# A change to a kernel

A Trainium2 kernel in Tile. Each change is traced through the code before it is run; then its result is given, and at the end why.

## The inputs

From the reference program:

~~~python
D_MODEL = 1024
BATCH = 1
SEQ = 512
DEPTH = 1
DEC_BATCH = 1
DEC_SEQ = 32
PAST_LEN = 128
CHUNK = 64
PLE_DIM = 256
M_HEADS = 4
M_INNER = 2 * D_MODEL
M_HD = M_INNER // M_HEADS
CONV_W = 4
H_EXPAND = 128
H_WIDTH = D_MODEL
H_HEADS = H_WIDTH // H_EXPAND
IN_SIZES = (M_INNER, M_INNER, M_INNER, M_HEADS, M_HEADS, H_WIDTH, H_WIDTH, H_WIDTH, H_WIDTH, D_MODEL, D_MODEL)
N_IN = 3 * M_INNER + 2 * M_HEADS + 4 * H_WIDTH + 2 * D_MODEL
EPS = 1e-6
kernel_name = 'mlstm_hgrn2_gated_stream_step'
_drawn_inputs = setup_inputs
def setup_inputs(seed: int = 0) -> dict:
    key = jax.random.key(seed)
    ks = jax.random.split(key, 32)
    nrm = lambda k, s, sc: jax.random.normal(k, s, jnp.float32) * sc
    return {
        'x_prompt': nrm(ks[0], (BATCH, SEQ, D_MODEL), 1.0),
        'x_sample': nrm(ks[1], (DEC_BATCH, DEC_SEQ, D_MODEL), 1.0),
        'state_conv': nrm(ks[2], (DEPTH, DEC_BATCH, CONV_W - 1, M_INNER), 1.0),
        'state_mlstm_C': nrm(ks[3], (DEPTH, DEC_BATCH, M_HEADS, M_HD, M_HD), 0.05),
        'state_mlstm_n': nrm(ks[4], (DEPTH, DEC_BATCH, M_HEADS, M_HD), 0.05),
        'state_mlstm_m': nrm(ks[5], (DEPTH, DEC_BATCH, M_HEADS), 1.0),
        'state_hgrn': nrm(ks[6], (DEPTH, DEC_BATCH, H_HEADS, H_EXPAND, H_EXPAND), 0.1),
        'p_prompt': nrm(ks[7], (DEPTH, BATCH, SEQ, PLE_DIM), 1.0),
        'p_sample': nrm(ks[8], (DEPTH, DEC_BATCH, DEC_SEQ, PLE_DIM), 1.0),
        'norm_g': 1.0 + nrm(ks[9], (DEPTH, D_MODEL), 0.1),
        'w_in': nrm(ks[10], (DEPTH, D_MODEL, N_IN), D_MODEL ** -0.5),
        'b_ig': nrm(ks[11], (DEPTH, M_HEADS), 0.1),
        'b_fg': jnp.linspace(3.0, 6.0, M_HEADS)[None, :] + nrm(ks[12], (DEPTH, M_HEADS), 0.1),
        'conv_w': nrm(ks[13], (DEPTH, CONV_W, M_INNER), CONV_W ** -0.5),
        'conv_b': nrm(ks[14], (DEPTH, M_INNER), 0.02),
        'w_qm': nrm(ks[15], (DEPTH, M_HEADS, M_HD, M_HD), M_HD ** -0.5),
        'w_km': nrm(ks[16], (DEPTH, M_HEADS, M_HD, M_HD), M_HD ** -0.5),
        'mnorm_g': 1.0 + nrm(ks[17], (DEPTH, M_INNER), 0.1),
        'm_skip': 1.0 + nrm(ks[18], (DEPTH, M_INNER), 0.1),
        'w_brm': nrm(ks[19], (DEPTH, M_INNER, D_MODEL), M_INNER ** -0.5),
        'hgrn_lb': nrm(ks[20], (DEPTH + 1, H_WIDTH), 0.1),
        'hnorm_g': 1.0 + nrm(ks[21], (DEPTH, H_WIDTH), 0.1),
        'w_brh': nrm(ks[22], (DEPTH, H_WIDTH, D_MODEL), H_WIDTH ** -0.5),
        'w_out': nrm(ks[23], (DEPTH, D_MODEL, D_MODEL), D_MODEL ** -0.5),
        'w_ple': nrm(ks[24], (DEPTH, PLE_DIM, D_MODEL), PLE_DIM ** -0.5),
        'w_pg': nrm(ks[25], (DEPTH, D_MODEL, D_MODEL), D_MODEL ** -0.5),
        'final_g': 1.0 + nrm(ks[26], (D_MODEL,), 0.1),
    }
def setup_inputs(seed=0):
    import zlib
    import numpy as np
    out = dict(_drawn_inputs(seed))
    spreads = {}
    factors = {'state_hgrn': 8.0, 'm_skip': 3.442}
    for name, (base, spread) in spreads.items():
        noise = np.random.default_rng([zlib.crc32(name.encode()), seed]).standard_normal(out[name].shape)
        drawn = base * np.exp(spread * noise) if base else spread * noise
        out[name] = __import__('jax').numpy.asarray(drawn.astype(out[name].dtype))
    for name, factor in factors.items():
        out[name] = (out[name] * factor).astype(out[name].dtype)
    return out
~~~

## The kernel

This version passes the check below. Parts that the changes do not touch are left out, as marked.

~~~python
from contextlib import ExitStack, nullcontext
import numpy as np
import concourse.bass as bass
import concourse.tile as tile
from concourse import mybir
from concourse._compat import with_exitstack
F32 = mybir.dt.float32
F32R = mybir.dt.float32r
I32 = mybir.dt.int32
U8 = mybir.dt.uint8
AF = mybir.ActivationFunctionType
ALU = mybir.AluOpType
AX = mybir.AxisListType
P = 128
D = 1024
KD = D // P
NS = 32
NP = 512
T = NS + NP
TH = T // 2
MH = 4
HD = 512
KH = HD // P
HH = 8
NB = NP // P
VW = HD + 4
VH = VW // 2
EPS = 1e-6
NEG = -1e30
HB = NP // 2 + NS
LEVELS = (1, 2, 4, 8, 16, 32, 64)
GAP = 20
QUADS = P // NS
STEPS = (2, 3, 3, 3, 3, 3, 3)
SLOT = 550
NSLOT = 22
NEVAC = 12
WP = 512
NRAW = 8
NSUM = 5
LEAD = 3
NPIECE = 5
AHEAD = 3
SCRATCH = 1024
RAWAHEAD = 4
WQ = 256
BRCONV = 2
EARLY = 8
WARM = 8
U3AT = 1
LASTBR = 2
WSPLIT = 256
U5, U7, U4, U6 = range(4)
TAIL = (5, 4)
V_FG, V_CW, V_CB, V_MG, V_SK, V_LB, V_HG, V_CS, V_GV = 0, 8, 72, 88, 104, 120, 136, 144, 192
NV = 195
@with_exitstack
def hybrid_step(ctx: ExitStack, tc: tile.TileContext, a, o):
    nc = tc.nc
    V, S, G, PE = nc.vector, nc.scalar, nc.gpsimd, nc.tensor
    cp = ctx.enter_context(tc.tile_pool(name="cp", bufs=1))
    wp = ctx.enter_context(tc.tile_pool(name="wp", bufs=NPIECE))
    xp = ctx.enter_context(tc.tile_pool(name="xp", bufs=KD // 2))
    sp = ctx.enter_context(tc.tile_pool(name="sp", bufs=NSLOT))
    tp = ctx.enter_context(tc.tile_pool(name="tp", bufs=2))
    pa = ctx.enter_context(tc.tile_pool(name="pa", bufs=2, space=bass.MemoryType.PSUM))
    dr = ctx.enter_context(tc.tile_pool(name="dr", bufs=1, space=bass.MemoryType.DRAM))
    pd = ctx.enter_context(tc.tile_pool(name="pd", bufs=4, space=bass.MemoryType.PSUM))
    def slot(name, dt=F32):
        return sp.tile([P, SLOT], dt, tag="s", name=name)
    def eslot(name, dt=F32):
        return sp.tile([P, SLOT], dt, tag="e", name=name, bufs=NEVAC)
    def small(name, shape, dt=F32, bufs=2, tag=None):
        return tp.tile(shape, dt, tag=tag or name, name=name, bufs=bufs)
    def two(ap):
        return ap.rearrange("p (a b) -> p a b", a=2)
    def phalves(name):
        return [pd.tile([P, 512], F32, tag="h", name=f"{name}{b}") for b in range(2)]
    def half(b):
        return slice(b * TH, (b + 1) * TH)
    def paux(name):
        return pa.tile([P, 2, 512], F32, tag="a", name=name)
    def split(src, name):
        hi, lo = slot(name + "h", F32R), slot(name + "l", F32R)
        S.copy(hi[:, :T], src)
        V.tensor_tensor(lo[:, :T], src, hi[:, :T].bitcast(F32), ALU.subtract)
        return hi, lo
    def pair_tile(name, ring):
        t = xp.tile([P, 2 * T], F32R, tag=f"x{ring}", name=name)
        return t[:, :T], t[:, T:]
    def psplit(src, name, ring):
        hi, lo = pair_tile(name, ring)
        S.copy(hi, src)
        V.tensor_tensor(lo, src, hi.bitcast(F32), ALU.subtract)
        return hi, lo
    def raw_piece(src, name):
        raw = wp.tile([P, WP], F32, tag="wr", name=name, bufs=NRAW)
        nc.sync.dma_start(raw[:, : src.shape[-1]], src)
        return raw
    made = {}
    def split_piece(raw, name, cols=WP, chunk=WP, eng=V):
        hi = wp.tile([P, WP], F32R, tag="wh", name=name + "h")
        lo = wp.tile([P, WP], F32R, tag="wl", name=name + "l")
        for c in range(0, cols, chunk):
            c = slice(c, min(c + chunk, cols))
            high = S.copy(hi[:, c], raw[:, c])
            low = eng.tensor_tensor(lo[:, c], raw[:, c], hi[:, c].bitcast(F32), ALU.subtract)
        made[name] = high, low
        return hi, lo
    def weight(src, name, cols=1024, eng=V, chunk=WP):
        raws = [(raw_piece(src[:, c : min(c + WP, cols)], f"{name}r{c}"), min(WP, cols - c)) for c in range(0, cols, WP)]
        return [split_piece(r, f"{name}{i}", n, chunk, eng) for i, (r, n) in enumerate(raws)]
    def part(w, c, m, x):
        return w[c // WP][x][:, c % WP : c % WP + m]
# ... lines 115 to 128 left out
    def rsqrt(y, v, p, n, iters=3):
        t = small("rsq_t", [P, 8], I32)
        u = small("rsq_u", [P, 8])
        V.tensor_scalar(t[:p, :n], v.bitcast(I32), 1, None, ALU.logical_shift_right)
        V.tensor_scalar(y.bitcast(I32), t[:p, :n], -1, 0x5F3759DF, ALU.mult, ALU.add)
        for _ in range(iters):
            V.tensor_tensor(u[:p, :n], y, y, ALU.mult)
            V.scalar_tensor_tensor(u[:p, :n], u[:p, :n], -0.5, v, ALU.mult, ALU.mult)
            V.scalar_tensor_tensor(y, u[:p, :n], 1.5, y, ALU.add, ALU.mult)
    vec = cp.tile([P, NV], F32, name="vec")
    def pick(out, op, base, chan, step, keep, fill):
        G.memset(out, keep)
        G.affine_select(
            out=out, in_=out, compare_op=op, fill=fill, base=base, pattern=[[step, P]], channel_multiplier=chan
        )
    NF = 3
    xt, wf = [], []
    def load(k):
        t = eslot(f"x{k}")
        nc.sync.dma_start(t[:, : T + 1], a["xT"][k])
        xt.append(t)
        wf.append([raw_piece(a["w_first"][k], f"wf{k}r")])
# ... lines 151 to 155 left out
    ident = cp.tile([P, P], F32, name="ident")
    pick(ident, ALU.not_equal, 0, 1, -1, 0.0, 1.0)
    ones = cp.tile([P, 2], F32, name="ones")
    G.memset(ones, 1.0)
    zero4 = cp.tile([P, 4], F32, name="zero4")
    G.memset(zero4, 0.0)
    one4 = cp.tile([P, 4], F32, name="one4")
    G.memset(one4, 0.0)
    G.memset(one4[:, 0:1], 1.0)
    def vcol(i):
        return vec[:, i : i + 1]
# ... lines 167 to 184 left out
    def bcast(out, r, i, m):
        PE.matmul(out, r[:m, i : i + 1].to_broadcast([m, P]), ident[:m, :m], start=True, stop=True)
    def conv_tile(ft):
        ub = eslot(f"ub{ft}")
        G.tensor_copy(ub[:, 0:3], vec[:, V_CS + 3 * ft : V_CS + 3 * ft + 3])
        G.tensor_copy(ub[:, 35:38], zero4[:, 0:3])
        return ub
    def conv_parts(ub):
        return (
            ((ub[:, 3:35], slice(0, NS)), (ub[:, 38 : 38 + TH - NS], slice(NS, TH))),
            ((ub[:, 38 + TH - NS : 550], slice(0, TH)),),
        )
    def conv_in(ft, acc, raw):
        ub = conv_tile(ft)
        for b, places in enumerate(conv_parts(ub)):
            for d, c in places:
                if raw:
                    V.tensor_tensor(d, acc[b][:, c], rb[:, b * TH + c.start : b * TH + c.stop], ALU.mult)
                else:
                    S.copy(d, acc[b][:, c])
        return ub
    def conv_scale(ub):
        for d, c in ((slice(3, 35), slice(0, NS)), (slice(38, 550), slice(NS, T))):
            V.tensor_tensor(ub[:, d], ub[:, d], rb[:, c], ALU.mult)
# ... lines 209 to 211 left out
    def steps(both, w, ks, off=0, step=P, m=P):
        for k in ks:
            for j, (x, xx) in enumerate(((0, x0[k][0]), (0, x0[k][1]), (1, x0[k][0]))):
                for b in range(2):
                    PE.matmul(
                        both[b][:m, :TH],
                        part(w, off + k * step, m, x),
                        xx[:, half(b)],
                        start=(k == 0 and j == 0),
                        stop=(k == KD - 1 and j == 2),
                    )
    uo = cp.tile([P, 16, 2, 3], F32, name="uo")
    ya_d = dr.tile([KD, P, T], F32, name="ya_d")
    ya = []
    st8 = [dict(ub=[], cc=[], cs=[], vt=[], z=[]) for _ in range(MH)]
    cmask = cp.tile([P, P], F32, name="cmask")
    pick(cmask, ALU.is_ge, 0, -1, 1, 0.0, NEG)
    anti = cp.tile([P, P], F32, name="anti")
    pick(anti, ALU.not_equal, 1 - P, 1, 1, 0.0, 1.0)
    cmask3 = cp.tile([3 * NS, NS], F32, name="cmask3")
    vone = cp.tile([3 * NS, 4], F32, name="vone")
# ... lines 233 to 235 left out
    def masks():
        t = cp.tile([P, T], F32, tag="lm", name="lmask")
        u, n = t[:, :T].bitcast(U8), len(LEVELS) * HB
        return u[:, :n].rearrange("p (l t) -> p l t", l=len(LEVELS)), u[:, n : n + NS]
    one, other = half(0), half(1)
    def xf_sums(k):
        ring = f"x{int(k in (1, 2))}"
        h = xp.tile([P, 4, TH], F32R, tag=ring, name=f"xfh{k}")
        l = xp.tile([P, 4, TH], F32R, tag=ring, name=f"xfl{k}")
        u = cp.tile([P, T], F32, tag="lm", name=f"xu{k}")
        x11, x12 = u[:, one], u[:, other]
        x21, x22 = (tp.tile([P, TH], F32, tag="half", name=f"xv{k}{b}", bufs=3) for b in range(2))
# ... lines 248 to 265 left out
        def __init__(self, key, unit, cut, then):
            self.key, self.unit, self.cut, self.then = key, unit, cut, then
            self.ps = None
        def raws(self):
            return [(self.unit, 0), (self.unit, 1)]
        def blocks(self, times):
            return [
                (
                    times[i],
                    [(self.unit, i // 2)] if i % 2 == 0 else [],
                    self.prepare(i // 2) if i % 2 == 0 else None,
                    self.run(i),
                    [self.key] if i == 3 else [],
                )
                for i in range(4)
            ]
        def prepare(self, i):
            def make(raw):
                if i == 0:
                    self.w = []
                self.w.append(split_piece(raw[self.unit, i], f"wi{self.unit}{i}"))
            return make
# ... lines 288 to 307 left out
    def plain(t):
        return t, tuple(((t[:, b * TH : (b + 1) * TH], slice(0, TH)),) for b in range(2))
    class Two:
        def __init__(self, outs, early=False, apart=False):
            self.keys, (self.unit, self.other), self.dests, self.thens = zip(*outs)
            self.sums, self.w, self.t, self.late, self.early, self.apart = {}, {}, {}, None, early, apart
            self.grows, self.alone = early or apart, False
        def begin(self):
            a, b = self.unit, self.other
            for name, u, i in (("s1", b, 1), ("s3", a, 0)):
                t = self.sum_tile(name)
                nc.sync.dma_start(t, w_in[b][:, :WP])
                G.dma_start(t, w_in[u][:, i * WP : (i + 1) * WP], accum_op=ALU.add)
        def sum_tile(self, name):
            self.sums[name] = wp.tile([P, WP], F32, tag="wu", name=f"w{name}{self.unit}", bufs=NSUM)
            return self.sums[name]
# ... lines 324 to 346 left out
        def make(self, *forms):
            def go(raw):
                with tc.high_priority() if self.apart else nullcontext():
                    for form in forms:
                        if form not in self.w:
                            self.form(form, raw)
            return go
# ... lines 354 to 356 left out
            def add(t, x, y):
                V.tensor_tensor(t, x, y, ALU.add)
# ... lines 359 to 371 left out
        def moving(self, form, k):
            plain_ = {"a11": (0, 0), "a12": (1, 0), "s4": (1, 1)}
            if form in plain_:
                i, b = plain_[form]
                return tuple(x[:, b * TH : (b + 1) * TH] for x in xs[i * (KD // 2) + k])
            n = {"s2": U6, "s3": U7, "s1": U5, "a22": U4}[form]
            return tuple(x[:, n] for x in xf[k])
        def run(self, form, half, start, after):
            def go():
                if form == "a11":
# ... lines 382 to 399 left out
        def keep(self, name, ps):
            t = tp.tile([P, TH], F32, tag="half", name=f"{name}{self.unit}", bufs=3)
            with tc.high_priority():
                S.copy(t, ps)
                self.t[name] = t
        def put(self, i, b, ps, t, how):
            with tc.high_priority():
                for d, c in self.tiles[i][1][b]:
                    if how == "add":
                        V.tensor_tensor(d, ps[:, c], t[:, c], ALU.add)
                    elif how == "minus":
                        V.scalar_tensor_tensor(d, ps[:, c], -1.0, t[:, c], ALU.mult, ALU.subtract)
                    else:
                        S.mul(d, ps[:, c], -1.0)
        def after1(self, ps):
            self.keep("t1", ps)
        def after6(self, ps):
            self.keep("t16", ps)
        def after7(self, ps):
            self.keep("t167", ps)
            if self.late is not None:
                self.put(1, 1, self.late, self.t["t167"], "minus")
        def after2(self, ps):
            self.put(0, 0, ps, self.t["t1"], "add")
        def after5(self, ps):
            if "t167" in self.t:
                self.put(1, 1, ps, self.t["t167"], "minus")
            else:
                self.late = ps
        def after4(self, ps):
            self.put(1, 0, ps, None, "flip")
            self.thens[1](self.tiles[1][0])
        def after3(self, ps):
            self.put(0, 1, ps, self.t["t16"], "add")
            self.thens[0](self.tiles[0][0])
    def pair(what, f, unit, dest, then, early=False):
        return Two(
            [((what, f + i), unit + i, lambda f=f + i: dest(f), lambda t, f=f + i: then(f, t)) for i in range(2)],
            early,
        )
    ALONE, HEAD, NEXT, PAIR = (0, 1, 2, 3), (0, 3, 1, 6, 5, 9, 11), (0, 3, 5, 6, 8, 9, 11), (0, 1, 5, 4, 6, 9, 10)
    class Pump:
        def __init__(self, todo):
            self.done, self.when, self.behind, self.pairs, self.limit, self.todo = 0, {}, None, None, None, todo
            order, base = [], 0
            for n, e in enumerate(todo):
                last = todo[n - 1] if n else None
                if isinstance(e, One):
                    times, length = ALONE, 4
                elif not e.grows:
                    times, length = NEXT if isinstance(last, Two) else HEAD, 7
                else:
# ... lines 452 to 454 left out
                base += length
            first = self.ids = [x[1:3] for x in sorted(order, key=lambda x: x[:3])]
            self.begins = [(first.index((n, 0)) - LEAD, e) for n, e in enumerate(todo) if isinstance(e, Two) and e.early]
            if todo[-1].__class__ is Two:
                todo[-1].alone = True
            self.order = [b for *_, b in sorted(order, key=lambda x: x[:3])]
# ... lines 461 to 466 left out
        def prepare(self, upto):
            while self.made < min(upto, self.limit or len(self.order)):
                b = self.order[self.made]
                while self.begins and self.begins[0][0] <= self.made:
                    self.begins.pop(0)[1].begin()
                if b[1]:
# ... lines 473 to 476 left out
                if b[2]:
                    after = self.pairs if isinstance(self.todo[self.ids[self.made][0]], Two) and self.pairs else self.behind
                    with tc.issue_after(after.ins) if after is not None else nullcontext():
                        b[2](self.raw)
                self.made += 1
        def steps(self):
            for i, b in enumerate(self.order):
                self.prepare(i + 1 + AHEAD)
                yield from b[3]()
        def clear(self, n):
            while True:
                i = (self.done + n) // 2
                begun = {x for x, _ in self.ids[:i]} & {x for x, _ in self.ids[i:]}
                if (self.done + n) % 2 == 0 and len(begun) < 2:
                    return n
                n += 1
        def to(self, n):
            while self.done < n:
                next(self.rest, None)
                self.done += 1
        def run(self, chain):
            for n in chain:
                self.to(self.done + n)
        def end(self):
            for _ in self.rest:
                pass
    def conv_first(ft, ub):
        G.tensor_copy(uo[:, ft, 0, :], ub[:, 547:550])
        G.tensor_copy(uo[:, ft, 1, :], ub[:, 32:35])
        cv = slot(f"cv{ft}")
        S.activation(cv[:, :547], ub[:, :547], AF.Identity, scale=vcol(V_CW + 4 * ft), bias=vcol(V_CB + ft))
        return cv
    def conv_rest(ft, ub, cv):
        for j in range(1, 4):
            V.scalar_tensor_tensor(
                cv[:, :547], ub[:, j : j + 547], vcol(V_CW + 4 * ft + j), cv[:, :547], ALU.mult, ALU.add
            )
    def conv_silu(ft, cv):
        c = slot(f"c{ft}")
        S.activation(c[:, :NS], cv[:, :NS], AF.Silu)
        S.activation(c[:, NS:T], cv[:, 35:547], AF.Silu)
        return c
    def conv(h):
        t = st8[h]
        ft = h * KH + len(t["cc"])
        ub = t["ub"][len(t["cc"])]
        cv = conv_first(ft, ub)
        conv_rest(ft, ub, cv)
        c = conv_silu(ft, cv)
        t["cc"].append(c)
        t["cs"].append(split(c[:, :T], f"cs{ft}"))
    def fill(h):
        def value(f, t):
            st8[h]["vt"][f] = t
        def gate(f, t):
            act = S.activation(t[:, :T], t[:, :T], AF.Silu)
            st8[h]["z"][f] = (t, act)
        def gate_one(f, acc):
            z = eslot(f"z{h}{f}")
            for b in range(2):
                with tc.high_priority():
                    out = V.tensor_copy(z[:, b * TH : (b + 1) * TH], acc[b][:, :TH])
            st8[h].setdefault("copies", []).append(out)
            act = S.activation(z[:, :T], z[:, :T], AF.Silu)
            st8[h]["z"][f] = (z, act)
        def inner_tile(f):
            ub = conv_tile((h + 1) * KH + f)
            return ub, conv_parts(ub)
        def inner(f, ub):
            st8[h + 1]["ub"][f] = ub
            if f == 0:
                conv(h + 1)
        st8[h]["z"] = [None] * KH
        todo = []
        if h:
            st8[h]["vt"] = [None] * KH
            todo += [pair("v", f, 16 + h * KH + f, lambda f: plain(eslot(f"vt{h}{f}")), value) for f in (0, 2)]
            todo += [pair("z", f, 32 + h * KH + f, lambda f: plain(eslot(f"z{h}{f}")), gate) for f in (0, 2)]
        else:
            todo += [One(("z", f), 32 + f, TH, lambda acc, f=f: gate_one(f, acc)) for f in range(KH)]
# ... lines 557 to 560 left out
    def stage_gates(fg, ig):
        e, bl, *rr, m, em = (slot(f"row{i}")[:MH, :T] for i in range(KD))
        lf = wl = e
        nm = m
        ct = tp.tile([P, T + NS], F32, tag="bc", name="rst")
        rst = ct[:MH, :T]
        ct = tp.tile([P, T + NS], F32, tag="bc", name="d0")
        d0 = ct[:MH, :T]
        S.activation(fg, fg, AF.Identity, bias=gv[:, 1:2])
# ... lines 570 to 572 left out
        S.activation(e, e, AF.Ln, bias=1.0)
# ... lines 574 to 597 left out
        S.activation(em, em, AF.Exp, scale=-1.0)
# ... lines 599 to 603 left out
        nm_d = dr.tile([MH, T + NS], F32, name="nm_d")
# ... lines 605 to 616 left out
    def stage_cols(rr, wl, em, r3s):
        pc = paux("cols")
        srcs = [(rr[i], b) for i in range(NB) for b in range(NB - i)] + [(wl, b) for b in range(NB)] + [(em, b) for b in range(NB)]
        for i, (r, b) in enumerate(srcs):
# ... lines 621 to 623 left out
        col = cp.tile([P, 18, MH], F32, name="col")
        V.tensor_copy(col.rearrange("p a b -> p (a b)"), pc[:, 0, :72])
        cols = cp.tile([3 * NS, 3, MH], F32, name="cols")
# ... lines 627 to 632 left out
    def stage_decay(h):
        bc = tp.tile([P, T + NS], F32, tag="bc", name=f"bc{h}")
        nc.sync.dma_start(bc, nm_d[h : h + 1, :].to_broadcast([P, T + NS]))
        d01 = [slot(f"dm{h}0"), slot(f"dm{h}1")]
        d2 = slot(f"dm{h}2")
        dj = [d01[0][:, 0:512], d01[1][:, 0:384], d2[:, 0:256], d2[:, 256:384]]
        ds = d2[: 3 * NS, 384 : 384 + NS]
# ... lines 640 to 648 left out
        wi = cp.tile([P, NS], F32, name=f"wi{h}")
        G.tensor_copy(wi, bc[:, T : T + NS])
        st8[h].update(dj=dj, ds=ds, wi=wi, decayed=decayed)
    def triple(src, name, after=None):
        t = small(name, [P, KH, 3, NS], bufs=1)
        for f in range(KH):
            with tc.issue_after(after.ins) if after is not None else nullcontext():
                last = G.tensor_copy(t[:, f], src[f][:, :NS].rearrange("p (o t) -> p o t", o=1).to_broadcast([P, 3, NS]))
        return t.rearrange("p f o t -> p f (o t)"), last
    def stage_k(h):
        cs = st8[h]["cs"]
        kf, ks = [], []
        for u in range(2):
            w = st8[h].pop("wk", None) or weight(a["w_km"][h, u], f"wk{h}{u}", eng=V if h else G)
            for f in range(2):
                acc = dense(w, f * P, 256, P, cs, f"k{h}{u}{f}")
                t = eslot(f"kf{h}{u}{f}")
                for b in range(2):
                    read = S.mul(t[:, half(b)], acc[b], HD**-0.5)
                if u == 0:
                    first = read
                kf.append(t)
                kh, kl = slot(f"kh{h}{u}{f}", F32R), slot(f"kl{h}{u}{f}", F32R)
                S.copy(kh[:, :NP], t[:, NS:T])
                V.tensor_tensor(kl[:, :NP], t[:, NS:T], kh[:, :NP].bitcast(F32), ALU.subtract)
                ks.append((kh, kl))
        ksm, copied = triple(kf, "ksm")
        st8[h].update(kf=kf, ks=ks, ksm=ksm, copied=copied)
        return first
    def stage_q(h, u):
        t = st8[h]
        if u == 0:
            t.update(qs=[], qf=small("qf", [P, KH * NS]), qw=small("qw", [P, KH, NS]))
        with tc.high_priority() if u and not h else nullcontext():
            w = t.pop("wq", None) or weight(a["w_qm"][h, u], f"wq{h}{u}")
        for f in range(2):
            acc = dense(w, f * P, 256, P, t["cs"], f"q{h}{u}{f}")
            i = u * 2 + f
            qh, ql = [eslot(f"q{n}{h}{i}", F32R) for n in "hl"] if h else pair_tile(f"q{i}", 1)
            S.copy(t["qf"][:, i * NS : (i + 1) * NS], acc[0][:, :NS])
            for b in range(2):
                with tc.high_priority():
                    read = S.copy(qh[:, half(b)], acc[b])
                    low = V.tensor_tensor(ql[:, half(b)], acc[b], qh[:, half(b)].bitcast(F32), ALU.subtract)
            t["qs"].append((qh, ql))
        if u:
            with tc.issue_after(read.ins):
                S.activation(small("silu", [1, 2]), ident[:1, :2], AF.Silu)
        return low
    def stage_scores(h):
        dj, ds, wi, ks, ksm, qs, qf, qw = (st8[h][k] for k in ("dj", "ds", "wi", "ks", "ksm", "qs", "qf", "qw"))
        for i in range(KH):
            G.tensor_tensor(qw[:, i], qf[:, i * NS : (i + 1) * NS], wi, ALU.mult)
        sh2, sl2 = slot(f"sh2{h}", F32R), slot(f"sl2{h}", F32R)
        st = []
        for j in range(NB):
            pn = paux(f"sc{h}{j}")
            n = NP - j * P
            for f in range(KH):
                for i, (x, y) in enumerate(((0, 0), (0, 1), (1, 0))):
                    PE.matmul(
                        pn[:, 0, :n],
                        ks[f][x][:, j * P : (j + 1) * P],
                        qs[f][y][:, NS + j * P : T],
                        start=(f == 0 and i == 0),
                        stop=(f == KH - 1 and i == 2),
                    )
            with tc.high_priority():
                V.tensor_tensor(dj[j], pn[:, 0, :n], dj[j], ALU.mult)
            if j < 2:
                sh, sl = slot(f"sh{h}{j}", F32R)[:, :n], slot(f"sl{h}{j}", F32R)[:, :n]
            else:
                sh, sl = (x[:, (j - 2) * 256 : (j - 2) * 256 + n] for x in (sh2, sl2))
            with tc.high_priority():
                S.copy(sh, dj[j])
                low = V.tensor_tensor(sl, dj[j], sh.bitcast(F32), ALU.subtract)
            st.append((sh, sl))
        pn = paux(f"scs{h}")
        for f in range(KH):
            PE.matmul(
                pn[: 3 * NS, 0, :NS],
                ksm[:, f],
                qf[:, f * NS : (f + 1) * NS],
                start=(f == 0),
                stop=(f == KH - 1),
            )
        dss = small("dss", [3 * NS, NS], F32R)
        V.tensor_tensor(ds, pn[: 3 * NS, 0, :NS], ds, ALU.mult)
        V.tensor_copy(dss, ds)
        V.tensor_tensor(dss[2 * NS :], ds[2 * NS :], dss[2 * NS :].bitcast(F32), ALU.subtract)
        st8[h].update(st=st, dss=dss)
        return low
    def memory(h, f, kw, vv, pool=paux):
        pn = pool(f"C{h}{f}")
        pn = pn if isinstance(pn, list) else [pn[:, 0], pn[:, 1]]
        for b in range(NB):
            for j, (x, y) in enumerate(((0, 0), (0, 1), (1, 0))):
                for g in range(2):
                    PE.matmul(
                        pn[g][:, :VH],
                        kw[b][x][:, f * P : (f + 1) * P],
                        vv[b][y][:, g * VH : (g + 1) * VH],
                        start=(b == 0 and j == 0),
                        stop=(b == NB - 1 and j == 2),
                    )
            if b < NB - 1:
                yield
        co = eslot(f"Co{h}{f}")
        with tc.high_priority():
            for g in range(2):
                S.copy(co[:, g * VH : (g + 1) * VH], pn[g][:, :VH])
        nc.sync.dma_start(o["Cp"][h, f], co[:, :VW])
        yield
    kv_d = dr.tile([2 * NB, 2, P, VW], F32, name="kv_d")
    def mchain(h, pump):
        t = st8[h]
        kf, ksm, wi = t["kf"], t["ksm"], t["wi"]
        kw = []
        for b in range(NB):
            yield 4 if h else 1
            pt = paux(f"kt{h}{b}")
            for f in range(KH):
                PE.transpose(pt[:, 0, f * P : (f + 1) * P], kf[f][:, NS + b * P : NS + (b + 1) * P], ident)
            kh, kl = slot(f"kwh{h}{b}", F32R), slot(f"kwl{h}{b}", F32R)
            wc = col[:, 10 + b, h : h + 1]
            with tc.high_priority():
                S.mul(kh[:, :HD], pt[:, 0, :], wc)
                V.scalar_tensor_tensor(kl[:, :HD], pt[:, 0, :], wc, kh[:, :HD].bitcast(F32), ALU.mult, ALU.subtract)
            kw.append((kh, kl))
        yield 4 if h else 1
        pt = paux(f"kts{h}")
        for f in range(KH):
            PE.transpose(pt[: 3 * NS, 0, f * P : (f + 1) * P], ksm[:, f], ident)
        kws = small("kws", [3 * NS, HD], F32R, bufs=1)
        wc = cols[:, 1, h : h + 1]
        with tc.high_priority():
            S.mul(kws, pt[: 3 * NS, 0, :], wc)
            lo = slice(2 * NS, 3 * NS)
            V.scalar_tensor_tensor(kws[lo], pt[lo, 0, :], wc[lo], kws[lo].bitcast(F32), ALU.mult, ALU.subtract)
        c0 = [eslot(f"c0{h}{f}") for f in range(KH)]
        for f in range(KH):
            nc.sync.dma_start(c0[f][:, :VW], a["C0"][h, f])
        if h:
            yield max(0, max(pump.when["v", f] for f in range(KH)) - pump.done)
        vt = t["vt"]
        vv = []
        for b in range(NB):
            yield 1
            pt = paux(f"vt{h}{b}")
            for f in range(KH):
                PE.transpose(pt[:, 0, f * P : (f + 1) * P], vt[f][:, NS + b * P : NS + (b + 1) * P], ident)
            if b < 2:
                vhl = sp.tile([P, 2, SLOT], F32R, tag="d", name=f"vhl{h}{b}", bufs=2)
                vh, vl = vhl[:, 0], vhl[:, 1]
            else:
                vh, vl = slot(f"vh{h}{b}", F32R), slot(f"vl{h}{b}", F32R)
            with tc.high_priority():
                S.copy(vh[:, :HD], pt[:, 0, :])
                V.tensor_tensor(vl[:, :HD], pt[:, 0, :], vh[:, :HD].bitcast(F32), ALU.subtract)
            G.tensor_copy(vh[:, HD:VW], one4)
            G.tensor_copy(vl[:, HD:VW], zero4)
            vv.append((vh, vl))
        yield 1
        pt = paux(f"vts{h}")
        vsm, copied = triple(vt, "vsm", t["copied"])
        for f in range(KH):
            PE.transpose(pt[: 3 * NS, 0, f * P : (f + 1) * P], vsm[:, f], ident)
        vs = small("vs", [3 * NS, VW], F32R, bufs=1)
        with tc.high_priority():
            S.copy(vs[:, :HD], pt[: 3 * NS, 0, :])
        G.tensor_copy(vs[:, HD:VW], vone)
        lo = slice(NS, 2 * NS)
        with tc.high_priority():
            low = V.tensor_tensor(vs[lo, :HD], pt[lo, 0, :], vs[lo, :HD].bitcast(F32), ALU.subtract)
        if h == 0:
            with tc.issue_after(low.ins):
                for k in (1, 2):
                    xf[k] = xf_sums(k)
        yield 4
        def new_memory(f, g):
            pn = pd.tile([P, 512], F32, tag="h", name=f"Cs{h}{f}{g}")
            v = slice(g * VH, (g + 1) * VH)
            PE.matmul(pn[:, :VH], kws[:, f * P : (f + 1) * P], vs[:, v], start=True, stop=True)
            with tc.high_priority():
                V.scalar_tensor_tensor(c0[f][:, v], c0[f][:, v], wi[:, NS - 1 : NS], pn[:, :VH], ALU.mult, ALU.add)
            if g:
                nc.sync.dma_start(o["Cs"][h, f], c0[f][:, :VW])
        parts = [(f, g) for f in range(KH) for g in range(2)]
        st, dss, qw = (t[k] for k in ("st", "dss", "qw"))
        def sample():
            pn = paux(f"nm{h}{NB}")
            for g in range(2):
                v = slice(g * VH, (g + 1) * VH)
                for f in range(KH):
                    PE.matmul(pn[f * NS : (f + 1) * NS, g, :VH], qw[:, f], c0[f][:, v], start=True, stop=f > 0)
                PE.matmul(pn[:NS, g, :VH], dss, vs[:, v], start=False, stop=True)
            ysm = slot(f"y{h}{NB}")
            with tc.high_priority():
                S.copy(two(ysm[:, :VW]), pn[:, :, :VH])
                for f in range(1, KH):
                    yl = slot(f"yl{h}{f}")
                    S.copy(two(yl[:NS, :VW]), pn[f * NS : (f + 1) * NS, :, :VH])
                    V.tensor_tensor(ysm[:NS, :VW], ysm[:NS, :VW], yl[:NS, :VW], ALU.add)
            return ysm
        ysm = sample()
        if h == MH - 1:
            for b in range(NB):
                for i in range(2):
                    nc.sync.dma_start(kv_d[b, i, :, :HD], kw[b][i][:, :HD].bitcast(F32))
                    nc.sync.dma_start(kv_d[NB + b, i, :, :VW], vv[b][i][:, :VW].bitcast(F32))
        else:
            for f in range(KH):
                for _ in memory(h, f, kw, vv):
                    pass
                new_memory(*parts.pop(0))
        stt = small("stat", [P, NB + 1, 2])
        den = small("den", [P, NB + 1])
        emc = small("emc", [P, NB + 1])
        V.memset(stt[:, NB, :], 1.0)
        V.memset(den[:, NB : NB + 1], 1.0)
        V.memset(emc[:, NB : NB + 1], 1.0)
        V.tensor_copy(emc[:, :NB], col[:, 14:18, h])
        V.tensor_copy(emc[:NS, NB : NB + 1], cols[:NS, 2, h : h + 1])
        def numbers(i, p, y):
            bs = small("bs", [P, 6])
            V.bn_stats(bs[:p], y[:p, :HD])
            V.bn_aggr(stt[:p, i, :], bs[:p])
            V.tensor_copy(den[:p, i : i + 1], y[:p, HD : HD + 1])
        yb = []
        numbers(NB, NS, ysm)
        for i in range(NB):
            pn = paux(f"nm{h}{i}")
            for j in range(i + 1):
                for q, (x, y) in enumerate(((0, 0), (0, 1), (1, 0))):
                    for g in range(2):
                        PE.matmul(
                            pn[:, g, :VH],
                            st[j][x][:, (i - j) * P : (i - j + 1) * P],
                            vv[j][y][:, g * VH : (g + 1) * VH],
                            start=(j == 0 and q == 0),
                            stop=(j == i and q == 2),
                        )
                if parts and i and (h == MH - 1 or i > 1):
                    new_memory(*parts.pop(0))
            y = slot(f"y{h}{i}")
            with tc.high_priority():
                S.copy(two(y[:, :VW]), pn[:, :, :VH])
                numbers(i, P, y)
            yb.append(y)
        yb.append(ysm)
        n5 = NB + 1
        with tc.high_priority():
            V.scalar_tensor_tensor(den, den, -1.0, den, ALU.mult, ALU.max)
            V.tensor_tensor(den, den, emc, ALU.max)
            V.reciprocal(den, den)
            vr, rs = small("vr", [P, n5]), small("rs", [P, n5])
            V.tensor_tensor(vr, stt[:, :, 1], den, ALU.mult)
            V.tensor_tensor(vr, vr, den, ALU.mult)
            V.tensor_scalar(vr, vr, EPS, None, ALU.add)
            rsqrt(rs, vr, P, n5)
            V.tensor_tensor(rs, rs, den, ALU.mult)
            mrs = small("mrs", [P, n5])
            V.scalar_tensor_tensor(mrs, stt[:, :, 0], -1.0, rs, ALU.mult, ALU.mult)
            for i in range(n5):
                p = P if i < NB else NS
                y = yb[i][:p, :HD]
                if i % 2:
                    S.activation(y, y, AF.Identity, scale=rs[:p, i : i + 1], bias=mrs[:p, i : i + 1])
                else:
                    V.tensor_scalar(y, y, stt[:p, i, 0:1], rs[:p, i : i + 1], ALU.subtract, ALU.mult)
        hs = []
        for f in range(KH):
            yield max(GAP if f == 0 else 1, pump.when["z", f] - pump.done)
            ft = h * KH + f
            pt = paux(f"yt{ft}")
            for b in range(NB):
                PE.transpose(pt[:, 0, b * P : (b + 1) * P], yb[b][:, f * P : (f + 1) * P], ident)
            PE.transpose(pt[:, 1, :P], yb[NB][:, f * P : (f + 1) * P], ident)
            c, (z, act) = t["cc"][f], t["z"][f]
            with tc.issue_after(act.ins):
                S.mul(c[:, :T], c[:, :T], vcol(V_SK + ft))
            g = vcol(V_MG + ft)
# ... lines 931 to 935 left out
    def stage_br(h):
        hs = st8[h]["hs"]
        for u in range(4):
            w = weight(a["w_brm"][h, u], f"wbm{h}{u}")
            for f in range(2):
                y = eslot(f"y{h}{u}{f}")[:, :T]
                if h:
                    nc.sync.dma_start(y, ya_d[u * 2 + f])
# ... lines 944 to 949 left out
                nc.sync.dma_start(ya_d[u * 2 + f], y)
            if h + 1 < MH and len(st8[h + 1]["cc"]) < KH:
                conv(h + 1)
        st8[h].clear()
        return made[f"wbm{h}31"][1]
    lb, lc = cp.tile([P, HH], F32, name="lb"), cp.tile([P, HH], F32, name="lc")
    def hgrn_bounds(decayed):
# ... lines 957 to 960 left out
        V.tensor_tensor(le[:, 1, :], l1, lm, ALU.subtract)
        with tc.issue_after(decayed.ins):
            S.activation(le, le, AF.Exp)
        def rest():
            V.tensor_tensor(lm, le[:, 0, :], le[:, 1, :], ALU.add)
            V.reciprocal(lm, lm)
            V.tensor_tensor(lb, le[:, 0, :], lm, ALU.mult)
            V.tensor_tensor(lc, le[:, 1, :], lm, ALU.mult)
# ... lines 969 to 984 left out
    with tc.manual_schedule(engines={mybir.EngineType.Activation, mybir.EngineType.DVE, mybir.EngineType.PE}):
        warm = small("warm", [P, P], bufs=1, tag="vsm")
        V.memset(warm, 0.0)
        wps = paux("warm")
        for _ in range(WARM):
            PE.matmul(wps[:, 0, :P], warm, warm, start=True, stop=True)
        acc = [phalves("u0"), phalves("u1")]
        pc = paux("r0pc")
        u2 = paux("u2")
        acc.append([u2[:, 0], u2[:, 1]])
        def products(k):
            for f in range(NF):
                steps(acc[f], wf[k][1:], (k,), f * P, 0)
        for k in range(KD):
# ... lines 999 to 1005 left out
            if k == 1:
                load(KD - 2)
                load(KD - 1)
            sqk = slot(f"r0q{k}")[:, :T]
            if k not in (0, 2):
                S.activation(sqk, t[:, :T], AF.Square)
            else:
# ... lines 1013 to 1030 left out
        steps(acc[3], w3, range(U3AT))
        pb = paux("r0pb")
        for b in range(NB):
            bcast(pb[:, 0, b * P : (b + 1) * P], r, b + 1, P)
        bcast(pb[:, 1, 0:NS], r, 0, NS)
        steps(acc[3], w3, range(U3AT, KD))
        rb = slot("rb")
        S.copy(rb[:, NS:T], pb[:, 0, :])
        S.copy(rb[:, :NS], pb[:, 1, :NS])
        conv_scale(uin[0])
        def norm(k):
            t = xt[k]
            V.scalar_tensor_tensor(t[:, :T], t[:, :T], t[:, T : T + 1], rb[:, :T], ALU.mult, ALU.mult)
            xh = cp.tile([P, T], F32R, name=f"xh{k}")
            xl = cp.tile([P, T], F32R, name=f"xl{k}")
            S.copy(xh, t[:, :T])
            xs.append((xh, xl))
        def norm_low(k):
            (V if k % 2 else G).tensor_tensor(xs[k][1], xt[k][:, :T], xs[k][0].bitcast(F32), ALU.subtract)
# ... lines 1050 to 1054 left out
        steps(gp, wg, range(KD), 0, 36, 36)
        fg = slot("fg")[:MH, :T]
        ig = slot("ig")[:MH, :T]
        wv = [weight(a["w_in"][16], "wv0", eng=G, chunk=WSPLIT)]
        norm_low(0)
# ... lines 1060 to 1076 left out
        def values():
            f = len(pv)
            pv.append(dense(wv[f], 0, P, P, xs if f else x0, f"v{f}"))
            if f + 2 < KH:
                wv.append(weight(a["w_in"][18 + f], f"wv{f + 2}", eng=G, chunk=WSPLIT))
        def values_out():
            t = eslot(f"vt{len(vt)}")
            for b in range(2):
                if vt:
                    S.copy(t[:, half(b)], pv[len(vt)][b])
                else:
                    V.tensor_tensor(t[:, half(b)], pv[0][b], rb[:, half(b)], ALU.mult)
            vt.append(t)
        def silu():
            f = len(cc)
            cc.append(conv_silu(f, cv[f]))
            hi, lo = slot(f"cs{f}h", F32R), slot(f"cs{f}l", F32R)
            S.copy(hi[:, :T], cc[f][:, :T])
            cs.append((hi, lo))
        def silu_low(f):
            hi, lo = cs[f]
            V.tensor_tensor(lo[:, :T], cc[f][:, :T], hi[:, :T].bitcast(F32), ALU.subtract)
# ... lines 1099 to 1119 left out
    with tc.manual_schedule(engines={mybir.EngineType.PE}):
        for h in range(MH):
            if h:
                stage_decay(h)
            else:
                st8[0].update(vt=vt, cc=cc, cs=cs)
                pump.to(EARLY)
                with tc.issue_after(st8[0]["copies"][0].ins):
                    next(gates)
            stage_k(h)
            if h == 0:
                st8[0]["wq"] = weight(a["w_qm"][0, 0], "wq00")
                with tc.issue_after(made["wq001"][0].ins), tc.issue_after(made["wk011"][1].ins):
                    *_, (nm_d, *rows) = gates
            stage_q(h, 0)
# ... lines 1135 to 1145 left out
            if h == 0:
                pump.pairs = low
                with tc.issue_after(low.ins):
                    for k in (0, 3):
                        xf[k] = xf_sums(k)
# ... lines 1151 to 1155 left out
            if h == 0:
                with tc.issue_after(last.ins):
                    lmask, smask = level_masks()
    nc.scalar.dma_start(o["u"], uo)
    NA = NP // 2
    def unrev(t):
        return t[:, HB - 1 :: -1]
    def view(t, off, dims):
        base = t[:, 0:T]
        return bass.AP(base.tensor, base.offset + off, [list(base.ap[0])] + [list(d) for d in dims])
# ... lines 1166 to 1169 left out
    def units():
        def both(h):
            if "both" not in hs[h]:
                t = sp.tile([P, 2, SLOT], F32, tag="d", name=f"hkq{h}", bufs=2)
                hs[h].update(both=(t[:, 0], t[:, 1]), pair=t)
            return hs[h]["both"]
        def forget(h, raw):
            lbc, lcc = lb[:, h : h + 1], lc[:, h : h + 1]
            tf, kk = eslot(f"tf{h}"), both(h)[0]
            for t, sign in ((tf, 1.0), (kk, -1.0)):
                S.activation(unrev(t), raw[:, :HB], AF.Sigmoid, scale=sign)
                S.activation(t[:, HB:T], raw[:, HB:T], AF.Sigmoid, scale=sign)
            S.activation(tf[:, :T], tf[:, :T], AF.Identity, scale=lcc, bias=lbc)
            S.mul(kk[:, :T], kk[:, :T], lcc)
            hs[h].update(tf=tf, kk=kk, kq=raw)
        def query(h, qq):
            tf, kk, kq = (hs[h][k] for k in ("tf", "kk", "kq"))
            q0 = eslot(f"q0{h}")
            S.activation(unrev(q0), qq[:, :HB], AF.Sigmoid)
            S.activation(q0[:, HB:T], qq[:, HB:T], AF.Sigmoid)
            V.tensor_tensor(unrev(q0), unrev(q0), qq[:, :HB], ALU.mult)
            V.tensor_tensor(q0[:, HB:T], q0[:, HB:T], qq[:, HB:T], ALU.mult)
            V.tensor_tensor(qq[:, :T], q0[:, :T], tf[:, :T], ALU.mult)
            V.tensor_tensor(kq[:, :T], q0[:, :T], kk[:, :T], ALU.mult)
            hs[h].update(q0=q0, qq=qq)
        def value_tile(h):
            t = eslot(f"hi{h}")
            return t, (
                ((t[:, HB - 1 : HB - 1 - TH : -1], slice(0, TH)),),
                ((t[:, HB - 1 - TH :: -1], slice(0, HB - TH)), (t[:, HB:T], slice(HB - TH, TH))),
            )
        def value(h, t):
            hs[h]["ii"] = t
        def gate(h, t):
            sg = slot(f"sg{h}")
            S.activation(sg[:, :T], t[:, :T], AF.Sigmoid)
            V.tensor_tensor(t[:, :T], t[:, :T], sg[:, :T], ALU.mult)
            hs[h]["gg"] = t
        def merge_a(f, t):
            S.activation(t[:, :T], t[:, :T], AF.Sigmoid)
            y = slot(f"ya{f}")[:, :T]
            nc.sync.dma_start(y, ya_d[f])
            gated.append(V.tensor_tensor(y, y, t[:, :T], ALU.mult))
            yas[f] = y
        def merge_b(f, t):
            S.activation(t[:, :T], t[:, :T], AF.Sigmoid)
            gbs[f] = t
# ... lines 1217 to 1235 left out
    def triangle(out, x, sign):
        n = x.shape[-1]
        G.affine_select(
            out=out, in_=x, compare_op=ALU.is_gt, fill=0.0, base=0, pattern=[[-sign, n]], channel_multiplier=sign
        )
    def chain(h):
        tf, kk, q0, qq, kq, ii = (hs[h][k] for k in ("tf", "kk", "q0", "qq", "kq", "ii"))
        at = tp.tile([P, NA + P], F32, tag="bc", name=f"at{h}")
# ... lines 1244 to 1250 left out
        for li, c in enumerate(LEVELS):
            smp = li == QUADS
            n = HB if smp else NA
            km = tp.tile([P, NA], F32, tag="vs", name=f"km{h}{c}", bufs=1)
# ... lines 1255 to 1317 left out
        aa = tp.tile([P, 2, 2, P], F32, tag="kws", name=f"aa{h}", bufs=1)
# ... lines 1319 to 1321 left out
        def quads(src, i):
            G.tensor_copy(snap[:, i], src[:, csmp].rearrange("p (o t) -> p o t", o=1).to_broadcast([P, QUADS, NS]))
            return snap[:, i].rearrange("p l t -> p (l t)")
# ... lines 1325 to 1328 left out
        kts, its = kit[:, 0], kit[:, 1]
# ... lines 1330 to 1385 left out
        S.activation(osq, osb, AF.Square, accum_out=hv[:, NB : NB + 1])
# ... lines 1387 to 1396 left out
    def finish(h):
        ov, osb, gg = (hs[h][k] for k in ("ov", "osb", "gg"))
        pt = paux(f"hoT{h}")
        for b, (_, _, j) in enumerate(chunks):
            PE.transpose(pt[:, 0, b * P : (b + 1) * P], ov[:, b * P : (b + 1) * P], ident if j else anti)
        PE.transpose(pt[:, 1, :P], osb, anti)
        g = vcol(V_HG + h)
        ob = slot(f"ob{h}")
        V.scalar_tensor_tensor(ob[:, NS:T], pt[:, 0, :], g, gg[:, NS:T], ALU.mult, ALU.mult)
        V.scalar_tensor_tensor(ob[:, :NS], pt[:, 1, P - NS : P], g, gg[:, :NS], ALU.mult, ALU.mult)
        obf.append(ob)
        hs[h].clear()
    obf, held = [], []
# ... lines 1410 to 1427 left out
    def ple_units(n):
        for f in range(len(ple), len(ple) + n):
            w = weight(a["w_ple"][f], f"wple{f}", cols=2 * P)
            acc = dense(w, 0, P, P, ps_, f"ple{f}")
            t = eslot(f"pleo{f}")
            with tc.high_priority():
                for b in range(2):
                    S.copy(t[:, half(b)], acc[b])
            ple.append(t)
# ... lines 1437 to 1446 left out
        yh, yl = ys[f]
# ... lines 1448 to 1461 left out
    kw, vv = xs[:NB], xs[NB:]
    blocks = ((0, P), (P, P), (2 * P, TH - 2 * P))
    def pg_unit(b, f):
        c = slice(b * TH, (b + 1) * TH)
        w = weight(a["w_pg"][f], f"wp{b}{f}")
        ps = pd.tile([P, 512], F32, tag="h", name=f"pg{b}{f}")[:, :TH]
# ... lines 1468 to 1481 left out
    def norm_bcast(b, r):
        pb = paux(f"r1pb{b}")
        for i, (t0, m) in enumerate(blocks):
            bcast(pb[:, 0, t0 : t0 + m], r, i, m)
        return pb
    def norm_out(b, pb):
        c = slice(b * TH, (b + 1) * TH)
        for f in range(KD):
            t = h1[f][:, c]
            V.scalar_tensor_tensor(t, t, vcol(V_FG + f), pb[:, 0, :TH], ALU.mult, ALU.mult)
            nc.sync.dma_start(o["y"][f, :, c], t)
    def memories():
        for f in range(KH):
            yield from memory(MH - 1, f, kw, vv, phalves)
# ... lines 1496 to 1510 left out
        for _ in range(TAIL[0]):
            next(rest)
        r = rms_cols(squares[1], blocks, "r11")
        for _ in range(TAIL[1]):
            next(rest)
        norm_out(1, norm_bcast(1, r))
        for _ in rest:
            pass
def _units(w, cols):
    k, f = w.shape
    return np.ascontiguousarray(
        w.reshape(k // P, P, f // cols, cols).transpose(2, 1, 0, 3).reshape(f // cols, P, k // P * cols)
    )
def _chan(v):
    return v.reshape(-1, P).T
def _sxt():
    p, t = np.arange(P)[:, None], np.arange(P)[None, :]
    s, q, u = p % NS, p // NS, t[:, :NS]
    band = (s > u) & ((s ^ u) >> q == 1)
    last = (p < NS) & (p > u) & ((p ^ u) >= NS // 2)
    return np.concatenate([p ^ t, band, last], axis=1).astype(np.float32)
def kernel(**inputs):
# ... lines 1533 to 1583 left out
    ins = {k: nc.dram_tensor("in_" + k, v.shape, mybir.dt.from_np(v.dtype), kind="ExternalInput").ap() for k, v in arrays.items()}
    res = {k: nc.dram_tensor("out_" + k, s, F32, kind="ExternalOutput").ap() for k, s in outs.items()}
# ... lines 1586 to 1603 left out
~~~

## The check

Each version is built for the chip and then run in the instruction-level simulator with its race detector on. The run must end, and the outputs must be finite and agree with the reference within bounds. A version can fail by a data race, a semaphore race, a deadlock, NaN or inf, wrong values, a read of memory that it has not written, or a refusal by the build. The simulator fills memory that was never written with NaN and refuses most reads of bytes that still belong to an earlier tile. Tile gives a tile its slot at its first write; tiles of one tag take their slots in the order in which the code first writes them, while other ready work may be reordered; a deadlock over slots is found when the kernel is built. The race detector takes semaphore waits and drains, with what follows from them, as order. Queue order serves between TensorE's matmuls and transposes, except in the row-tile case below; on another engine it does not order a compute instruction's write after an earlier compute instruction's read, whatever the distance. It also counts as data races, when nothing orders them, two engines on one PSUM bank and 32-partition quadrant, reads included; two matmuls from different row tiles of one tiling mode into one bank and quadrant; and two Pool instructions in which different Q7 cores both read or both write the same 16 partitions, the cores being counted from each operand's start partition. A wait on an engine's compute instruction covers its earlier compute instructions. Most reads of SBUF or PSUM bytes last written under another tensor's name are refused, padding included.

## Change 1, to the kernel above

~~~diff
--- before.py
+++ after.py
@@ -738,7 +738,7 @@
         V.tensor_tensor(dss[2 * NS :], ds[2 * NS :], dss[2 * NS :].bitcast(F32), ALU.subtract)
         st8[h].update(st=st, dss=dss)
         return low
-    def memory(h, f, kw, vv, pool=paux):
+    def memory(h, f, kw, vv, pool=paux, after=None):
         pn = pool(f"C{h}{f}")
         pn = pn if isinstance(pn, list) else [pn[:, 0], pn[:, 1]]
         for b in range(NB):
@@ -754,7 +754,7 @@
             if b < NB - 1:
                 yield
         co = eslot(f"Co{h}{f}")
-        with tc.high_priority():
+        with tc.high_priority(), tc.issue_after(after.ins) if after is not None else nullcontext():
             for g in range(2):
                 S.copy(co[:, g * VH : (g + 1) * VH], pn[g][:, :VH])
         nc.sync.dma_start(o["Cp"][h, f], co[:, :VW])
@@ -844,13 +844,14 @@
                 PE.matmul(pn[:NS, g, :VH], dss, vs[:, v], start=False, stop=True)
             ysm = slot(f"y{h}{NB}")
             with tc.high_priority():
-                S.copy(two(ysm[:, :VW]), pn[:, :, :VH])
+                first = S.copy(two(ysm[:, :VW]), pn[:, :, :VH])
                 for f in range(1, KH):
-                    yl = slot(f"yl{h}{f}")
-                    S.copy(two(yl[:NS, :VW]), pn[f * NS : (f + 1) * NS, :, :VH])
-                    V.tensor_tensor(ysm[:NS, :VW], ysm[:NS, :VW], yl[:NS, :VW], ALU.add)
-            return ysm
-        ysm = sample()
+                    V.tensor_tensor(
+                        two(ysm[:NS, :VW]), pn[f * NS : (f + 1) * NS, :, :VH], two(ysm[:NS, :VW]), ALU.add
+                    )
+            return ysm, first
+        if h < MH - 1:
+            ysm, read = sample()
         if h == MH - 1:
             for b in range(NB):
                 for i in range(2):
@@ -858,7 +859,7 @@
                     nc.sync.dma_start(kv_d[NB + b, i, :, :VW], vv[b][i][:, :VW].bitcast(F32))
         else:
             for f in range(KH):
-                for _ in memory(h, f, kw, vv):
+                for _ in memory(h, f, kw, vv, after=read):
                     pass
                 new_memory(*parts.pop(0))
         stt = small("stat", [P, NB + 1, 2])
@@ -875,7 +876,8 @@
             V.bn_aggr(stt[:p, i, :], bs[:p])
             V.tensor_copy(den[:p, i : i + 1], y[:p, HD : HD + 1])
         yb = []
-        numbers(NB, NS, ysm)
+        if h < MH - 1:
+            numbers(NB, NS, ysm)
         for i in range(NB):
             pn = paux(f"nm{h}{i}")
             for j in range(i + 1):
@@ -895,6 +897,9 @@
                 S.copy(two(y[:, :VW]), pn[:, :, :VH])
                 numbers(i, P, y)
             yb.append(y)
+            if i == 0 and h == MH - 1:
+                ysm, _ = sample()
+                numbers(NB, NS, ysm)
         yb.append(ysm)
         n5 = NB + 1
         with tc.high_priority():
~~~

### Trace

1. Hunks, in order.
- `memory` gains `after`.
- Its two `Co` copies (ScalarE, reading the `C{h}{f}` PSUM pair) are traced under `tc.issue_after(after.ins)` when `after` is given.
- `sample` names its first ScalarE copy `first`. The three `yl` slots (tag "s") and their copies go, and VectorE now adds straight from PSUM partitions 32f..32f+31. It returns `(ysm, first)`.
- `sample()` is called early only for h < 3.
- `memory(h, f, kw, vv, after=read)` for h < 3.
- `numbers(NB, NS, ysm)` is early only for h < 3.
- For h = 3, `sample()` and `numbers` come after the i = 0 numerator.

2. Syntax and names. `with A, B if cond else C:` parses as two context items, the second conditional. `read` exists only for h < 3, and only the `else` branch uses it. The late `memory(MH - 1, f, kw, vv, phalves)` has `after=None`, so it gets `nullcontext()`. `first` is a ScalarE instruction, as are the `Co` copies, so the edge does apply to them.

3. Operand legality of the new add. Inputs are `pn[f*NS:(f+1)*NS, :, :VH]`, shape [32, 2, 258] with VW = 516, and `two(ysm[:NS, :VW])`, also [32, 2, 258]. Exactly one tensor is from PSUM, which the Trainium skill's PSUM page allows for VectorE. The NCC_IBIR297 comparison covers SBUF inputs only, and there is one of those. The output is fp32 in place with the same element order. Legal.

4. Does the add collide with ScalarE in the banks of `pn`? The first copy `S.copy(two(ysm[:, :VW]), pn[:, :, :VH])` writes `ysm`, and each add reads `ysm`, so Tile makes the first add wait for that copy. No later ScalarE instruction touches this tile. Closed by that data dependency.

5. For h = 3, are the samples' operands still old memory? The numerators start with i = 0, j = 0. `if parts and i and (...)` is false at i = 0, so no `new_memory` has been called. `sample()` then reads `c0`, and the first `parts.pop(0)` comes at i = 1, j = 0. Old `c0` is read before the VectorE overwrite, and Tile tracks that write after read. `vs`, `dss`, `qw` stay live by use. Column NB of `stt` and `den` is memset before the loop and then overwritten for 32 partitions. `yb.append(ysm)` still gives index 4. Values hold.

6. Now the added ordering for h < 3. What must happen before `first` can issue? It is the first write of `ysm`, which is `slot(f"y{h}{NB}")`, tag "s", NSLOT = 22. Count the live "s" tiles at that point for h = 0.
- `kwh`/`kwl` for b = 0..3: 8, read next in `memory`.
- `vhl` for b = 0, 1 is tag "d", so it counts zero; `vh`/`vl` for b = 2, 3: 4, read in `memory` and in the numerators.
- `sh`/`sl` for j = 0, 1: 4; `sh2`, `sl2`: 2. All are read in the numerator loop, later in PE order.
- `cc`: 4, made by `conv_silu` as `slot(f"c{ft}")`, read by `S.mul(c[:, :T], ...)` after the whole numerator loop.

The sum is 8 + 4 + 4 + 2 + 4 = 22.

7. Could any of these be over-counted? The `cs` tiles end at the q products and the `kh`/`kl` of `stage_k` at the scores, and both are excluded already. `dm` tiles end with `sl` and `dss` and are excluded. `kf`, `vt`, `c0`, `z` and `Co` are tag "e". `qs` is in `xp` for h = 0. The 22 counted tiles each have a printed reader after `sample()`. So all 22 slots are held, and `ysm` is the 23rd tile. Anything extra in the omitted lines can only add to the occupancy.

8. Which of the 22 can free first? PE is under `manual_schedule`, so its order is the code's: sample matmuls, `memory` f = 0..3 with `new_memory` between, then numerators. The `st` tiles and the upper `vh`/`vl` wait for numerators; `cc` waits longer. The `kw` tiles are read by every `memory` f: `kw[b][x][:, f * P : (f + 1) * P]`. The first to end is `kw[0]`, at f = 3, b = 0. So `ysm` gets its slot only once PE has reached `memory` f = 3.

9. How far can PE go? `pa` has bufs = 2 and each `paux` takes one tile of two banks.
- The sample's `nm{h}4` holds slot 0 until `first` and the adds have read it.
- `C{h}0` takes slot 1; its 24 matmuls run.
- `new_memory(0, 0)` uses a `pd` tile and VectorE, and needs no "s" slot.
- `C{h}1` needs a `pa` slot. Slot 0 is held by the sample until `first`. Slot 1 is held by `C{h}0` until its two `Co` copies.

10. Before the change, the `Co` copies needed only the matmuls and an "e" slot. ScalarE is not manually scheduled in this part, so those ready copies could be placed ahead of the blocked `ysm` copy. C0 to C3 could pass through slot 1, the `kw` tiles then ended, and `ysm` and `yl` could get slots. That resolves how NSLOT = 22 sufficed.

11. After the change, the copies of `C{h}0` carry an edge to `first`. The cycle for h = 0 is:
- `first` waits for an "s" slot;
- that slot waits for `kw[0]`'s last reader in `memory` f = 3;
- f = 3 follows `C{h}1` in PE order, which waits for a `pa` slot;
- that `pa` slot waits for either `first` itself or the `Co` copies of f = 0;
- those copies wait for `first`.

Every arm leads back to `first`. Removing the `yl` slots does not help, since `ysm` itself is the 23rd tile.

12. Could h = 3 be met earlier or matter? There, `kw` is drained by DMAs to `kv_d`, so `y30` and then `ysm` find slots. The `nm30` tile and the sample tile fit the two `pa` slots. No cycle there, but head 0 comes first.

13. Weighing. The new add, the late sample and the operand rules close. The issue edge closes a ring over "s" and `pa` slots in head 0 on every schedule, because PE order is fixed. The remaining uncertainty is the slot count where stage lines are omitted, though the printed live tiles alone reach 22. The forecast is a deadlock over slots, found when the kernel is built.

Verdict before the run: it deadlocks (chance of passing: 7 in 100).

### Result

The version deadlocked.

~~~text
DeadlockException: Deadlock detected!
Tile stat_6136 (needed by I-6139, InstMemset from kernel.py::868) is waiting for a slot of tag 'stat' (without tag= or offset=, a tile's tag is its name) of pool 'tp' (bufs=2); all of that tag's slots are held by stat_1990, stat_4042.
Tile den_6137 (needed by I-6140, InstMemset from kernel.py::869) is waiting for a slot of tag 'den' (without tag= or offset=, a tile's tag is its name) of pool 'tp' (bufs=2); all of that tag's slots are held by den_1991, den_4043.
Tile emc_6138 (needed by I-6141, InstMemset from kernel.py::870) is waiting for a slot of tag 'emc' (without tag= or offset=, a tile's tag is its name) of pool 'tp' (bufs=2); all of that tag's slots are held by emc_1992, emc_4044.
Tile bc3_7095 (needed by I-7096, InstDMACopy from kernel.py::635) is waiting for a slot of tag 'bc' of pool 'tp' (bufs=2); all of that tag's slots are held by bc1_2907, bc2_5001.
Tile vhl10_3760 (needed by I-3763, InstTensorCopy from kernel.py::808) is waiting for a slot of tag 'd' of pool 'sp' (bufs=2); all of that tag's slots are held by vhl00_1691, vhl01_1713.
Tile vs_3854 (needed by I-3856, InstTensorCopy from kernel.py::819) is waiting for a slot of tag 'vs' (without tag= or offset=, a tile's tag is its name) of pool 'tp' (bufs=1); all of that tag's slots are held by vs_1774.
Tile y04_1855 (needed by I-1856, InstTensorCopy from kernel.py::847) is waiting for a slot of tag 's' of pool 'sp' (bufs=22); all of that tag's slots are held by c0_807, c1_881, c2_905, c3_968, kwh00_1603, kwh01_1618, kwh02_1639, kwh03_1654, kwl00_1604, kwl01_1619, kwl02_1640, kwl03_1655, sh00_1487, sh01_1505, sh20_1471, sl00_1488, sl01_1506, sl20_1472, vh02_1733, vh03_1752, vl02_1734, vl03_1753.
Tile C01_1892 (needed by I-1893, InstMatmult from kernel.py::747) is waiting for a slot of tag 'a' of pool 'pa' (bufs=2); all of that tag's slots are held by C00_1860, nm04_1844.
[cut]
~~~

## Trying a fix

Step 11's ring is the fault: y04_1855 lacks one of the 22 "s" slots, while C01_1892 finds both "a" slots held by nm04_1844 and C00_1860. The repair supplies `ysm` with storage outside "s": tag "bc", idle once `bc0` has been read.

~~~diff
--- before.py
+++ after.py
@@ -843,5 +843,5 @@
                     PE.matmul(pn[f * NS : (f + 1) * NS, g, :VH], qw[:, f], c0[f][:, v], start=True, stop=f > 0)
                 PE.matmul(pn[:NS, g, :VH], dss, vs[:, v], start=False, stop=True)
-            ysm = slot(f"y{h}{NB}")
+            ysm = tp.tile([P, T + NS], F32, tag="bc", name=f"y{h}{NB}")
             with tc.high_priority():
                 first = S.copy(two(ysm[:, :VW]), pn[:, :, :VH])
~~~

The first sample copy no longer waits for `kw`, so the copies behind it drain `C00` and PE goes on. Width 516 fits in 544 columns and no space is added. Over the two "bc" slots, `bc{h}` and the sample rows alternate; each sample tile ends at its head's transposes, before the next one's first write. The risk is a left-out user of "bc", or a later fault that this deadlock hid. Chance of passing: 80 in 100.

The patched version passed the check.

The pass confirms that taking `ysm` out of tag "s" opens the ring; the patched version was not run on a chip. The patch cures the fault and keeps every hunk. The forecast's "Width 516 fits in 544 columns" is wrong: the tile is `[P, T + NS]`, 576 columns. It gives up some room for `bc{h+1}` to load early. That "bc" is free in time rests partly on left-out readers, a guess the pass bears out.

## Why change 1 failed

The rule, that a tile gets its slot at its first write and a slot deadlock is found when the kernel is built, is the stated check; the edge is in the code. Before the change the `Co` copies carried no edge to the sample's copy, so they could free their PSUM tiles while `ysm` waited. The waits of later heads and of `vs_3854` are likely consequences.

The build stops while the instructions are being ordered, so no program exists and nothing reaches a chip.

The trace in hindsight. Step 11 decided it, on the counts of steps 6 and 9. VW = 516, VH = 258 and 24 matmuls per `memory` call also recount correctly. Step 10's account of the earlier version is an inference from the missing edge; the message does not show that schedule. Step 12, on head 3 finding slots, rested on no full count, and no run tested it with `ysm` in tag "s". The patched version keeps the late `sample()` and the direct PSUM adds, which settles steps 3 to 5 for the check.

To carry over. When an instruction is queued behind another with `tc.issue_after`, check whether the one in front still waits for something, such as a slot, and whether that comes only from work that needs the queued instruction to have run, here to free a PSUM tile.
